# A change to a kernel

A Trainium2 kernel in raw Bass. Each change is traced through the code before it is run; then its result is given, and at the end why.

## The inputs

From the reference program:

~~~python
D_MODEL = 1024
BATCH = 1
SEQ = 128
DEPTH = 1
DEC_BATCH = 1
DEC_SEQ = 512
PAST_LEN = 128
GRID_W = 64
POOL_WIDTH = 512
POOL_GROUPS = 4
POOL_GROUP_DIM = POOL_WIDTH // POOL_GROUPS
POOL_WINDOWS = (2, 4, 8, 16)
N_RET_HEADS = 4
RET_DK = 128
RET_DV = 256
RET_QK_WIDTH = N_RET_HEADS * RET_DK
RET_V_WIDTH = N_RET_HEADS * RET_DV
IN_WIDTH = POOL_WIDTH + 2 * RET_QK_WIDTH + 2 * RET_V_WIDTH
RET_CHUNK = 128
N_BRANCHES = 2
N_EXPERTS = 16
EXPERT_FF = 2816
EC_CAPACITY_FACTOR = 2
ROPE_BASE = 10000.0
EPS = 1e-6
kernel_name = "hybrid_pool_retention_ec_moe_diffusion_step"
_drawn_inputs = setup_inputs
def setup_inputs(seed: int = 0) -> dict:
    key = jax.random.key(seed)
    ks = jax.random.split(key, 26)
    f32 = jnp.float32
    nrm = lambda k, shape, s: jax.random.normal(k, shape, f32) * s
    gamma0 = 1.0 - 2.0 ** (-5.0 - np.arange(N_RET_HEADS, dtype=np.float32))
    decay_init = jnp.asarray(np.log(-np.log(gamma0)).astype(np.float32))
    return {
        "x_prompt": nrm(ks[0], (BATCH, SEQ, D_MODEL), 1.0),
        "x_sample": nrm(ks[1], (DEC_BATCH, DEC_SEQ, D_MODEL), 1.0),
        "c": nrm(ks[2], (DEC_BATCH, D_MODEL), 1.0),
        "state_ret": nrm(ks[3], (DEC_BATCH, DEPTH, 2, N_RET_HEADS, RET_DK, RET_DV), 1.0),
        "c_ctx": nrm(ks[4], (D_MODEL,), 1.0),
        "w_ada": nrm(ks[5], (DEPTH, D_MODEL, 6 * D_MODEL), 0.5 * D_MODEL ** -0.5),
        "b_ada": nrm(ks[6], (DEPTH, 6 * D_MODEL), 0.02),
        "norm1_g": 1.0 + nrm(ks[7], (DEPTH, D_MODEL), 0.02),
        "w_in": nrm(ks[8], (DEPTH, D_MODEL, IN_WIDTH), D_MODEL ** -0.5),
        "w_pool": nrm(ks[9], (DEPTH, POOL_GROUPS, POOL_GROUP_DIM, POOL_GROUP_DIM), POOL_GROUP_DIM ** -0.5),
        "pool_scale": 1.0 + nrm(ks[10], (DEPTH, POOL_WIDTH), 0.02),
        "w_pool_out": nrm(ks[11], (DEPTH, POOL_WIDTH, D_MODEL), POOL_WIDTH ** -0.5),
        "ret_decay": decay_init[None, None, :] + nrm(ks[12], (DEPTH, 2, N_RET_HEADS), 0.05),
        "ret_gn_g": 1.0 + nrm(ks[13], (DEPTH, RET_V_WIDTH), 0.02),
        "w_ret_out": nrm(ks[14], (DEPTH, RET_V_WIDTH, D_MODEL), RET_V_WIDTH ** -0.5),
        "w_branch_gate": nrm(ks[15], (DEPTH, D_MODEL, N_BRANCHES * D_MODEL), D_MODEL ** -0.5),
        "b_branch_gate": nrm(ks[16], (DEPTH, N_BRANCHES * D_MODEL), 0.02),
        "w_out": nrm(ks[17], (DEPTH, D_MODEL, D_MODEL), D_MODEL ** -0.5),
        "norm2_g": 1.0 + nrm(ks[18], (DEPTH, D_MODEL), 0.02),
        "w_router": nrm(ks[19], (DEPTH, D_MODEL, N_EXPERTS), D_MODEL ** -0.5),
        "w_exp_gate": nrm(ks[20], (DEPTH, N_EXPERTS, D_MODEL, EXPERT_FF), D_MODEL ** -0.5),
        "w_exp_up": nrm(ks[21], (DEPTH, N_EXPERTS, D_MODEL, EXPERT_FF), D_MODEL ** -0.5),
        "w_exp_down": nrm(ks[22], (DEPTH, N_EXPERTS, EXPERT_FF, D_MODEL), EXPERT_FF ** -0.5),
        "final_norm_g": 1.0 + nrm(ks[23], (D_MODEL,), 0.02),
    }
def setup_inputs(seed=0):
    import zlib
    import numpy as np
    out = dict(_drawn_inputs(seed))
    spreads = {}
    factors = {'pool_scale': 8.0,
     'ret_gn_g': 8.0,
     'b_branch_gate': 8.0,
     'norm2_g': 8.0,
     'final_norm_g': 2.907}
    for name, (base, spread) in spreads.items():
        noise = np.random.default_rng([zlib.crc32(name.encode()), seed]).standard_normal(out[name].shape)
        drawn = base * np.exp(spread * noise) if base else spread * noise
        out[name] = __import__('jax').numpy.asarray(drawn.astype(out[name].dtype))
    for name, factor in factors.items():
        out[name] = (out[name] * factor).astype(out[name].dtype)
    return out
~~~

## The kernel

This version passes the check below. Parts that the changes do not touch are left out, as marked.

~~~python
import numpy as np
import concourse.bass as bass
from concourse import mybir
from contextlib import ExitStack
F32 = mybir.dt.float32
F32R = mybir.dt.float32r
I32 = mybir.dt.int32
U32 = mybir.dt.uint32
ALU = mybir.AluOpType
ACT = mybir.ActivationFunctionType
AX = mybir.AxisListType
P = 128
D = 1024
KT = D // P
L_S, L_P = 512, 128
NS = L_S // P
NT = NS + 1
T = L_S + L_P
HALF = T // 2
# ... lines 20 to 22 left out
DK = 128
DV = 256
NE = 16
FF = 2816
C_S, C_P = 2 * L_S // NE, 2 * L_P // NE
CAP = C_S + C_P
GRID_W = 64
EPS = 1e-6
WB = 2048
# ... lines 32 to 37 stand in the diff
CHUNKS = ((0, 512), (512, 1024), (1024, FH))
EB = 2 * FH
PER = 4
NB = 6 * PER
RAW_E = 2 * PER
SPLIT_E = 3
DOWN_AT, DOWN_N = (0, 3, 6, 9), (3, 3, 3, 2)
# ... lines 45 to 63 left out
    row, col = (tok // GRID_W).astype(np.float32), (tok % GRID_W).astype(np.float32)
# ... lines 65 to 75 left out
def trunk_blocks():
    ada = [("ada", b) for b in range(24)]
# ... lines 78 to 81 left out
BLOCKS = trunk_blocks()
INDEX = {b: n for n, b in enumerate(BLOCKS)}
QKV = BLOCKS[8:16]
BRANCH = BLOCKS[32:]
def acc_units():
    out = []
    out += [(("ada", b, 0), "act") for b in range(8)]
    for b in QKV:
        out += [(b + (lt,), "act") for lt in range(NT)]
    for h in range(H):
        out += [(("kvf", h, lt), "state") for lt in (0, 1, 2)] + [(("kvb", h, lt), "state") for lt in (3, 2, 1)]
        out += [(("kvf", h, 4), "dve"), (("kvb", h, 4), "dve")]
        for lt in range(NT + 1):
            if lt < NT:
                out.append((("sc", h, lt), "dve"))
            if lt:
                out.append((("o", h, lt - 1), "act"))
            if lt < 4:
                out.append((("ada", 8 + 4 * h + lt, 0), "act"))
# ... lines 101 to 109 stand in the diff
    return out
def tr_units():
    out = [(("vec", 0, 0), "act"), (("h", 0, 0), "h"), (("h", 0, 1), "h")]
    for b in QKV[:4]:
        for lt in range(NT):
# ... lines 115 to 120 left out
    for h in range(H):
        if h:
# ... lines 123 to 131 stand in the diff
    def __init__(self, units, banks):
        self.at = {u: i for i, (u, _) in enumerate(units)}
        self.engine = [e for _, e in units]
        self.banks = banks
        self.n = len(units)
    def bank(self, u):
        return self.banks[self.at[u] % len(self.banks)]
    def full(self, u):
        return self.at[u] + 1
    def previous(self, u):
# ... lines 142 to 146 left out
            n *= 4
        if self.engine[i] == "product":
# ... lines 149 to 154 stand in the diff
          w_router, w_exp_gate, w_exp_up, w_exp_down, final_norm_g, tables, y_prompt, y_sample, new_state):
    ctx = ExitStack()
    with ctx:
        base = 16512
        def at(name, offset, shape, dt=F32):
            return nc.alloc_sbuf_tensor_at(name, shape, dt, offset=base + offset)
        A, X, CC, RT, HT, M0 = 0, 45056, 65536, 116736, 141312, 174080
        act_hi, act_lo = at("act_hi", A, [P, KT, T], F32R), at("act_lo", A + 20480, [P, KT, T], F32R)
# ... lines 163 to 166 left out
        x2 = at("x2", X, [P, NT, D])
# ... lines 168 to 180 left out
        raw_t = at("raw_t", RT, [P, RAW_T, WB])
        wt_hi, wt_lo = at("wt_hi", HT, [P, SPLIT_T, WB], F32R), at("wt_lo", HT + 16384, [P, SPLIT_T, WB], F32R)
# ... lines 183 to 203 left out
        kpow = misc("kpow", [P, 2])
        edge = misc("edge", [P, 4, 16])
        mv = misc("mv", [P, NT, 2])
        small = misc("small", [P, 64])
        wr_sb = misc("wr_sb", [P, KT, NE])
        wp_sb = misc("wp_sb", [P, 4, P])
        dead = place[0]
# ... lines 211 to 223 left out
        rtmp = at("rtmp", dead + 6912, [P, 2, HALF])
        g1_b = at("g1_b", dead + 9472, [P, 2, D])
        gs2_b = at("gs2_b", dead + 17664, [P, 2, D])
        adar = at("adar", dead + 25856, [96, P])
        assert dead + 25856 + 512 <= 229344 - base
        raw_e = [at("raw_e0", CC, [P, PER * EB]), at("raw_e1", A, [P, PER * EB])]
# ... lines 230 to 258 stand in the diff
        ada_ps = bank[7]
        h2_dram = nc.dram_tensor("h2_scratch", (T, D), F32, kind="Internal").ap()
        acc_dram = nc.dram_tensor("acc_scratch", (T, D), F32, kind="Internal").ap()
        ada_dram = nc.dram_tensor("ada_scratch", (96, P), F32, kind="Internal").ap()
        def sem(name):
            return ctx.enter_context(nc.semaphore(name))
        s_x = [sem(f"s_x{i}") for i in range(NT)]
        s_cond, s_const, s_decay, s_s0 = sem("s_cond"), sem("s_const"), sem("s_decay"), [sem("s_s0a"), sem("s_s0b")]
        s_pow = sem("s_pow")
        w_landed = [sem(f"w_landed{i}") for i in range(RAW_T)]
        w_hi_done, w_lo_done, ada_done = sem("w_hi_done"), sem("w_lo_done"), sem("ada_done")
        acc_full = sem("acc_full")
        acc_read = {"act": sem("acc_read_act"), "dve": sem("acc_read_dve")}
        tr_full = sem("tr_full")
        tr_read = {"act": sem("tr_read_act"), "dve": sem("tr_read_dve")}
        s_scond, s_ada0, s_ada, s_gs = sem("s_scond"), sem("s_ada0"), sem("s_ada"), sem("s_gs")
        s_x2, s_fg = sem("s_x2done"), sem("s_fg")
        s_ms, s_sqrt, s_rstd, s_xn = sem("s_ms"), sem("s_sqrt"), sem("s_rstd"), sem("s_xn")
# ... lines 277 to 281 left out
        s_state, s_outst, s_stdma = sem("s_state"), sem("s_outst"), sem("s_stdma")
        s_mv, s_osq, s_on = sem("s_mv"), sem("s_osq"), sem("s_on")
        s_adar, s_adaw, s_bc = sem("s_adar"), sem("s_adaw"), sem("s_bc")
        s_gsil, s_gmul, s_ghi, s_glo = sem("s_gsil"), sem("s_gmul"), sem("s_ghi"), sem("s_glo")
        acc_read["state"], acc_read["product"] = s_state, s_gmul
        s_pool, s_pooled = sem("s_pool"), sem("s_pooled")
# ... lines 288 to 294 stand in the diff
        e_landed = [sem(f"e_landed{i}") for i in range(RAW_E)]
        e_hi, e_lo, e_used = sem("e_hi"), sem("e_lo"), sem("e_used")
        e_silu, e_hid, e_tr, e_tr_hi, e_tr_split = (sem(n) for n in ("e_silu", "e_hid", "e_tr", "e_tr_hi", "e_tr_split"))
        e_free = [sem(f"e_free{i}") for i in range(2)]
        s_hold = sem("s_hold")
        e_out, e_idx, e_gath, s_g2 = sem("e_out"), sem("e_idx"), sem("e_gath"), sem("s_g2")
        s_eps, s_fin, s_y, s_out = sem("s_eps"), [sem(f"s_fin{i}") for i in range(NT)], sem("s_y"), sem("s_out")
        block = ctx.enter_context(nc.Block())
        def x_dram(lt):
# ... lines 304 to 313 stand in the diff
        def wait_raw_free(eng, n):
            before = n - RAW_T
            if 0 <= before < WHOLE:
                eng.wait_ge(acc_full, ACC.full(("ada", before, 0)))
            elif before >= WHOLE:
                eng.wait_ge(w_lo_done, before - WHOLE + 1)
        def e_raw(n):
            return raw_e[n % RAW_E // PER][:, n % PER * EB:(n % PER + 1) * EB]
# ... lines 322 to 331 left out
        def _(sp):
# ... lines 333 to 367 left out
        def _(pool):
# ... lines 369 to 474 left out
            for cnd in range(2):
                pool.dma_start(sh2_b[cnd].rearrange("p (j q) -> p j q", j=8),
                               ada_row(3, cnd).to_broadcast([P, 8, P])).then_inc(s_sh2, 16)
            for y in range(24, 40):
                ct, f = divmod(y - 24, 2)
                pool.wait_ge(s_ghi, y + 1)
# ... lines 481 to 497 stand in the diff
            def hold():
                nc.gpsimd.tensor_tensor(small[:, 62:64], kpow[:], kpow[:], ALU.add).then_inc(s_hold, 1)
            def gather():
                pool.indirect_dma_start(x_rows[:], None, h2_dram, bass.IndirectOffsetOnAxis(idx_gather[:, 0:1], 0))\
                    .then_inc(e_gath, 16)
            def scatter():
                pool.indirect_dma_start(acc_dram, bass.IndirectOffsetOnAxis(idx_scatter[:, 0:1], 0), out_rows[:], None,
                                        compute_op=ALU.add).then_inc(s_acc, 16)
# ... lines 506 to 511 stand in the diff
                    pool.wait_ge(e_tr, NG * e + 2)
                    pool.wait_ge(s_hold, 2 * e + 1)
# ... lines 514 to 523 left out
        def qk_t(s, tr):
# ... lines 525 to 527 left out
            dst = (q_t if kind == "q" else k_t)[:, 2 * i:2 * i + 2, lt * P:(lt + 1) * P]
# ... lines 529 to 537 left out
        def _(act):
            steps = [0]
            def tick(ins):
                steps[0] += 1
                ins.then_inc(act_step, 1)
                act.wait_ge(act_step, steps[0])
            load_vectors(act, 4, 8)
            def split(m):
                if m >= len(BLOCKS):
                    return
# ... lines 548 to 555 stand in the diff
            def tr(u):
                act.wait_ge(tr_full, TR.full(u))
                return bank[TR.bank(u)]
            def decay_tables():
                act.wait_ge(s_decay, 16)
                nc.scalar.activation(lgam[:], lgam[:], ACT.Exp).then_inc(s_exp, 1)
# ... lines 562 to 652 left out
            for m in range(32, 52):
# ... lines 654 to 668 left out
                for cc in range(4 if kind == "po" else 2):
                    for f in range(2):
# ... lines 671 to 684 left out
                        elif kind in ("sr", "sp"):
# ... lines 686 to 689 left out
                            dst, b0 = (mix, 8) if kind == "sr" else (sig_p, 0)
                            nc.scalar.activation(dst[:, ct, span], src, ACT.Sigmoid, bias=bbg[:, b0 + ct:b0 + ct + 1])\
                              .then_inc(acc_read["act"], 1)
                        elif kind == "po":
                            ct = 4 * i + cc
                            z = 2 * ct + f
                            act.wait_ge(s_gmul, 24 + z + 1)
# ... lines 697 to 725 stand in the diff
                                     bank[2 + i][:, 0:4 * CAP].rearrange("p (a b) -> p a b", a=4), ACT.Copy).then_inc(e_tr_hi, 1)
            def hid_hi(e, g):
                act.wait_ge(e_tr, NG * e + 2 + g + 1)
                t0, n = FTH * (g // 2) + TILE_EDGE[g % 2], TILE_EDGE[g % 2 + 1] - TILE_EDGE[g % 2]
# ... lines 730 to 740 stand in the diff
                for n in range(NB):
                    if n in TR_AFTER:
# ... lines 743 to 745 left out
                    if n + SPLIT_E < NB:
# ... lines 747 to 749 left out
                    if n in (3, 11):
                        half = n // RAW_E
                        act.wait_ge(e_used, e * NB + n + 1 + SPLIT_E)
                        act.wait_ge(e_hid, 6 * e + 3 * half + 3)
                        for c, (c0, c1) in enumerate(CHUNKS):
                            nc.scalar.activation(silu_g[:, c0:c1], bank[c][0:CAP, 0:c1 - c0], ACT.Silu).then_inc(e_silu, 1)
# ... lines 756 to 766 stand in the diff
                nc.scalar.activation(y_sq[:, lt % 2, :], y_tile[:, lt, :], ACT.Square, accum_out=small[:, lt:lt + 1])\
                  .then_inc(act_step, 1)
# ... lines 769 to 772 left out
        def _(dve):
            steps = [0]
            def tick(ins):
                steps[0] += 1
                ins.then_inc(dve_step, 1)
                dve.wait_ge(dve_step, steps[0])
            def split(m):
                if m >= len(BLOCKS):
# ... lines 781 to 788 stand in the diff
            def tr(u):
                dve.wait_ge(tr_full, TR.full(u))
                return bank[TR.bank(u)]
            def decay_tables():
                dve.wait_ge(s_exp, 1)
                nc.vector.tensor_scalar(lgam[:], lgam[:], -1.0, None, ALU.mult).then_inc(s_lgam, 1)
# ... lines 795 to 934 left out
            for m in range(32, 52):
# ... lines 936 to 950 left out
                for cc in range(4 if kind == "po" else 2):
                    for f in range(2):
# ... lines 953 to 972 left out
                        elif kind == "po":
# ... lines 974 to 980 left out
                            nc.vector.tensor_tensor(rtmp[:, z % 2, :], src, sig_p[:, ct, span], ALU.mult)\
                              .then_inc(acc_read["dve"], 1)
                            dve.wait_ge(acc_read["dve"], DVE_READ[kind, i, cc, f])
                            nc.vector.tensor_tensor(rtmp[:, z % 2, :], rtmp[:, z % 2, :], mix[:, ct, span], ALU.add)\
                              .then_inc(s_gmul, 1)
                            z += 1
# ... lines 987 to 1056 stand in the diff
                    cur = aff_t[:, src, lo:lo + n]
                    tick(nc.vector.max(top_v[:, o], cur))
                    nc.vector.max_index(top_i[:, o], top_v[:, o], cur).then_inc(s_top, 1)
                    if r + 1 < cap // 8:
# ... lines 1061 to 1067 stand in the diff
            nc.vector.tensor_copy(idx_all[:], src[0:CAP, 0:NE]).then_inc(s_idx, 1)
            dve.wait_ge(s_idx, 1)
            nc.vector.tensor_copy(idx_gather[:], idx_all[:, 0:1]).then_inc(e_idx, 1)
            src = tr(("ga", 0, 0))
            nc.vector.tensor_copy(gate_all[:], src[0:CAP, 0:NE]).then_inc(s_idx, 1)
            dve.wait_ge(s_idx, 2)
            def x_lo(e, i):
                dve.wait_ge(e_tr_hi, NG * e + i + 1)
                nc.vector.tensor_tensor(xs_lo[:, 4 * i:4 * i + 4, :],
                                        bank[2 + i][:, 0:4 * CAP].rearrange("p (a b) -> p a b", a=4),
                                        xs_hi[:, 4 * i:4 * i + 4, :].bitcast(F32), ALU.subtract).then_inc(e_tr_split, 1)
            def hid_lo(e, g):
                dve.wait_ge(e_tr_hi, NG * e + 2 + g + 1)
                t0, n = FTH * (g // 2) + TILE_EDGE[g % 2], TILE_EDGE[g % 2 + 1] - TILE_EDGE[g % 2]
# ... lines 1082 to 1093 stand in the diff
            def expert(e, last):
                if not last:
                    dve.wait_ge(e_gath, 16 * e + 16)
                    nc.vector.tensor_copy(idx_gather[:], idx_all[:, bass.ds(e + 1, 1)]).then_inc(e_idx, 1)
                for n in range(NB):
# ... lines 1099 to 1106 left out
                    if n == 13:
                        dve.wait_ge(s_acc, 16 * NT + 16 * e)
                        col = slice(e, e + 1) if isinstance(e, int) else bass.ds(e, 1)
# ... lines 1110 to 1137 left out
        def _(pe):
            mm = nc.tensor.matmul
            def acc(u):
                before = ACC.previous(u)
                if before:
                    pe.wait_ge(acc_read[before[0]], before[1])
                return bank[ACC.bank(u)]
            def tr(u):
                before = TR.previous(u)
                if before:
                    pe.wait_ge(tr_read[before[0]], before[1])
                return bank[TR.bank(u)]
            def transpose(dst, src):
                n = src.shape[0]
                return nc.tensor.transpose(dst, src, ident[0:n, 0:n])
# ... lines 1153 to 1179 left out
            def by_tokens(b, hi, lo, after=None):
                m = INDEX[b]
                pe.wait_ge(w_lo_done, m - WHOLE + 1)
                wh = wt_hi[:, m % SPLIT_T, :].rearrange("p (k f) -> p k f", k=KT)
                wl = wt_lo[:, m % SPLIT_T, :].rearrange("p (k f) -> p k f", k=KT)
                for lt in range(NT):
                    if b == ("q", 0):
                        if lt + 1 < NT:
                            h_transpose(lt + 1)
                        pe.wait_ge(s_hlo, 2 * lt + 2)
                    o = acc(b + (lt,))[:, 0:256]
                    sl = slice(lt * P, (lt + 1) * P)
                    pairs = [pr for k in range(KT) for pr in ((hi[:, k, sl], wh[:, k, :]), (lo[:, k, sl], wh[:, k, :]),
                                                               (hi[:, k, sl], wl[:, k, :]))]
                    three(o, pairs, 3 * KT).then_inc(acc_full, 1)
                    if after:
                        after(lt)
                return m
# ... lines 1198 to 1261 left out
            for h in range(H):
# ... lines 1263 to 1270 left out
                for lt in range(NT + 1):
# ... lines 1272 to 1274 left out
                    if lt:
# ... lines 1276 to 1279 left out
                        if t < NS:
                            mm(o, qf[:, t, :], s0[:, h % 2, 0, :] if t == 0 else states[:, t - 1, :], start=False, stop=False)
                            ins = mm(o, qb[:, t, :], s0[:, h % 2, 1, :] if t == 3 else states[:, 3 + 2 - t, :],
# ... lines 1283 to 1290 left out
            for m in range(32, 52):
# ... lines 1292 to 1295 left out
                if b == ("sp", 0):
                    pe.wait_ge(s_pooled, 1)
                    pe.wait_ge(s_const, 16 * N_CONST)
                    for g in range(4):
                        for f in range(2):
                            mm(acc(("pg", g, f))[:, 0:HALF], wp_sb[:, g, :], pooled[:, g, f * HALF:(f + 1) * HALF],
                               start=True, stop=True).then_inc(acc_full, 1)
                if b == ("po", 0):
                    pe.wait_ge(s_glo, 24)
                hi, lo = {"ro": (ret_hi, ret_lo), "po": (py_hi, py_lo)}.get(kind, (act_hi, act_lo))
                by_channels(b, hi, lo, 4 if kind == "po" else KT, 512 if kind == "po" else 256)
                if b == ("g", 0):
# ... lines 1308 to 1349 stand in the diff
            def x_group(e, i):
                pe.wait_ge(e_gath, 16 * e + 16)
                for a in range(4):
                    k = 4 * i + a
                    ins = transpose(bank[2 + i][:, a * CAP:(a + 1) * CAP], x_rows[:, k * P:(k + 1) * P])
                ins.then_inc(e_tr, 1)
            def hid_group(e, g):
# ... lines 1357 to 1362 left out
                for i in range(n):
                    ins = transpose(bank[HID_BANK[g]][:, i * CAP:(i + 1) * CAP], hid[:, (t0 + i) * P:(t0 + i + 1) * P])
# ... lines 1365 to 1414 left out
HID_BANK = (6, 7, 0, 1)
TR_AFTER = {8: 0, 9: 1, 16: 2, 17: 3}
X_AFTER = {18: 0, 19: 1}
N_CONST = 6
N_VEC = 108
def _counts(units, engine):
    out, n = {}, 0
    for u, e in units:
        if e == engine:
# ... lines 1424 to 1430 stand in the diff
ACT_READ_U = [ACT_READ["u", g // 2, g % 2, 1] for g in range(4)]
ACT_READ_O = {(h, lt): ACT_READ["o", h, lt] for h in range(H) for lt in range(NT)}
ACT_READ_G = [ACT_READ["g", z // 4, z // 2 % 2, z % 2] for z in range(16)]
ACT_READ_SR = ACT_READ["sr", 3, 1, 1]
# ... lines 1435 to 1441 stand in the diff
        "w_router", "w_exp_gate", "w_exp_up", "w_exp_down", "final_norm_g"]
_OUTS = [(1, L_P, D), (1, L_S, D), (1, 1, 2, H, DK, DV)]
# ... lines 1444 to 1459 left out
~~~

## The check

Each version is built for the chip and then run in the instruction-level simulator with its race detector on. The run must end, and the outputs must be finite and agree with the reference within bounds. A version can fail by a data race, a semaphore race, a deadlock, NaN or inf, wrong values, a read of memory that it has not written, or a refusal by the build. The simulator fills memory that was never written with NaN and refuses most reads of bytes that still belong to an earlier tile. The race detector takes semaphore waits and drains, with what follows from them, as order. Queue order serves between TensorE's matmuls and transposes, except in the row-tile case below; on another engine it does not order a compute instruction's write after an earlier compute instruction's read, whatever the distance. It also counts as data races, when nothing orders them, two engines on one PSUM bank and 32-partition quadrant, reads included; two matmuls from different row tiles of one tiling mode into one bank and quadrant; and two Pool instructions in which different Q7 cores both read or both write the same 16 partitions, the cores being counted from each operand's start partition. A wait on an engine's compute instruction covers its earlier compute instructions. Most reads of SBUF or PSUM bytes last written under another tensor's name are refused, padding included.

## Change 1, to the kernel above

~~~diff
--- before.py
+++ after.py
@@ -32,6 +32,7 @@
 RAW_T = 3
 SPLIT_T = 2
 WHOLE = 8
+ORDER = (4, 0, 1, 2, 3)
 FT = FF // P
 FTH = FT // 2
 FH = FF // 2
@@ -101,9 +102,7 @@
     for b in BRANCH:
         if b == ("sp", 0):
             out += [(("pg", g, f), "product") for g in range(4) for f in range(2)]
-        if b[0] == "wo":
-            out += [(b + (lt,), "dve") for lt in range(NT)]
-        else:
+        if b[0] != "wo":
             engine = "act" if b[0] in ("g", "u", "sr", "sp") else "dve"
             n = 4 if b[0] == "po" else 2
             out += [(b + (c, f), engine) for c in range(n) for f in range(2)]
@@ -123,9 +122,11 @@
             out += [(("on", h - 1, lt), "act") for lt in range(NT)]
     out += [(("ada", 0, 0), "act")]
     out += [(("on", H - 1, lt), "act") for lt in range(NT)]
-    for lt in range(NT):
+    for lt in ORDER:
         out += [(("h2", lt, 0), "act"), (("h2", lt, 1), "act")]
-    out += [(("af", 0, 0), "act"), (("af", 1, 0), "act")]
+        if lt == ORDER[2]:
+            out += [(("af", 1, 0), "act")]
+    out += [(("af", 0, 0), "act")]
     out += [(("ix", 0, 0), "dve"), (("ga", 0, 0), "dve")]
     return out
 class Plan:
@@ -149,6 +150,10 @@
             n += 16
         return self.engine[i], n
 ACC = Plan(acc_units(), (0, 1, 2, 3, 4))
+LAST_IN = {ACC.banks[i % 5]: i for i in range(ACC.n - 5, ACC.n)}
+OLDEST = sorted(LAST_IN, key=lambda b: LAST_IN[b])
+WO_BANKS = ((7, OLDEST[0]), (OLDEST[1], OLDEST[2]), (OLDEST[3], OLDEST[4]))
+LG_BANK = OLDEST[3]
 TR = Plan(tr_units(), (5, 6))
 def build(nc, x_prompt, x_sample, c, state_ret, c_ctx, w_ada, b_ada, norm1_g, w_in, w_pool, pool_scale,
           w_pool_out, ret_decay, ret_gn_g, w_ret_out, w_branch_gate, b_branch_gate, w_out, norm2_g,
@@ -230,29 +235,31 @@
         SP0 = CC + 45056
         we_hi = [at(f"we_hi{i}", SP0 + o, [P, EB], F32R) for i, o in enumerate((0, 22528, 45056))]
         we_lo = [at(f"we_lo{i}", o, [P, EB], F32R) for i, o in enumerate((SP0 + 11264, SP0 + 33792, X))]
-        h2 = at("h2", SP0 + 22528, [P, 3, D])
-        x2_sq = at("x2_sq", SP0 + 11264, [P, D])
-        h2_t = at("h2_t", HT + 8192, [P, 2, D])
+        wo_hi = [wt_hi[:, 0, :], wt_hi[:, 1, :], at("wo_hi2", CC, [P, WB], F32R)[:], at("wo_hi3", CC + 40960, [P, WB], F32R)[:]]
+        wo_lo = [wt_lo[:, 0, :], wt_lo[:, 1, :], at("wo_lo2", CC + 8192, [P, WB], F32R)[:],
+                 at("wo_lo3", CC + 24576, [P, WB], F32R)[:]]
+        r_tmp = [at("r_tmp0", CC + 49152, [P, 512]), at("r_tmp1", dead + 4096, [P, 512])]
+        x2_sq = at("x2_sq", RT, [P, D])
+        h2_t = at("h2_t", RT + 8192, [P, 2, D])
+        h2 = at("h2", RT + 16384, [P, 2, D])
         sh2_b = [at("sh2_sample", dead + 26400, [P, D]), at("sh2_prompt", dead, [P, D])]
-        lg_t = at("lg_t", HT + 16384, [NE, T])
-        aff = at("aff", HT + 18944, [P, NT, NE])
-        aff_t = at("aff_t", HT + 19264, [NE, 2, T])
-        top_v = at("top_v", HT + 24384, [NE, CAP])
-        top_i = at("top_i", HT + 24704, [NE, CAP], U32)
-        top_f = at("top_f", HT + 25024, [NE, CAP])
-        assert HT + 25344 <= SP0 + 56320 and SP0 + 56320 == HT + 25600
+        aff_t = at("aff_t", dead + 4096, [NE, 2, T])
+        aff = at("aff", dead + 30496, [P, NT, NE])
+        top_v = at("top_v", dead + 30816, [NE, CAP])
+        top_i = at("top_i", dead + 31136, [NE, CAP], U32)
+        top_f = at("top_f", dead + 31456, [NE, CAP])
         hd_hi, hd_lo = at("hd_hi", HT + 25600, [P, FT, CAP], F32R), at("hd_lo", dead, [P, FT, CAP], F32R)
         x_rows, out_rows = at("x_rows", X + 11264, [CAP, D]), at("out_rows", X + 15360, [CAP, D])
         silu_g, hid = at("silu_g", dead + 7040, [CAP, FH]), at("hid", dead + 12672, [CAP, FH])
         g2_rows = at("g2_rows", dead + 18304, [CAP, D])
         xs_hi, xs_lo = at("xs_hi", dead + 22400, [P, KT, CAP], F32R), at("xs_lo", dead + 24960, [P, KT, CAP], F32R)
         fg_b = at("fg_b", dead + 27520, [P, D])
-        idx_all = at("idx_all", dead + 31616, [CAP, NE], I32)
-        gate_all = at("gate_all", dead + 31680, [CAP, NE])
-        gate_cur = at("gate_cur", dead + 31744, [CAP, 1])
-        idx_gather = at("idx_gather", dead + 31776, [CAP, 1], I32)
-        idx_scatter = at("idx_scatter", dead + 31808, [CAP, 1], I32)
-        assert dead + 31840 <= 229344 - base, dead
+        idx_all = at("idx_all", dead + 31776, [CAP, NE], I32)
+        gate_all = at("gate_all", dead + 31840, [CAP, NE])
+        gate_cur = at("gate_cur", dead + 31904, [CAP, 1])
+        idx_gather = at("idx_gather", dead + 31936, [CAP, 1], I32)
+        idx_scatter = at("idx_scatter", dead + 31968, [CAP, 1], I32)
+        assert dead + 32000 <= 229344 - base, dead
         y_tile = at("y_tile", CC, [P, NT, D])
         y_sq = at("y_sq", CC + 20480, [P, 2, D])
         bank = [ctx.enter_context(nc.psum_tensor(f"bank{i}", [P, 512], F32)) for i in range(8)]
@@ -288,7 +295,8 @@
         s_x2in = [sem(f"s_x2in{i}") for i in range(NT)]
         s_mixfree = sem("s_mixfree")
         dve_step, act_step = sem("dve_step"), sem("act_step")
-        s_sh2, s_lg, s_lgt, s_lg_rows = sem("s_sh2"), sem("s_lg"), sem("s_lgt"), sem("s_lg_rows")
+        s_sh2, s_lg = sem("s_sh2"), sem("s_lg")
+        wo_full, wo_read = sem("wo_full"), sem("wo_read")
         s_h2, s_h2w, s_acc = sem("s_h2"), [sem(f"s_h2w{i}") for i in range(NT)], sem("s_acc")
         s_rmax, s_rexp, s_aff = sem("s_rmax"), sem("s_rexp"), sem("s_aff")
         s_top, s_idx = sem("s_top"), sem("s_idx")
@@ -304,10 +312,12 @@
             return x_sample[0, lt * P:(lt + 1) * P, :] if lt < NS else x_prompt[0]
         def w_source(b):
             kind, i = b
-            col = {"ada": 0, "u": 0, "q": 512, "k": 1024, "v": 1536, "g": 2560, "sr": D, "ro": 0, "sp": 0, "wo": 0}
-            mat = {"ada": w_ada, "sr": w_branch_gate, "sp": w_branch_gate, "ro": w_ret_out, "wo": w_out}
+            col = {"ada": 0, "u": 0, "q": 512, "k": 1024, "v": 1536, "g": 2560, "sr": D, "ro": 0, "sp": 0}
+            mat = {"ada": w_ada, "sr": w_branch_gate, "sp": w_branch_gate, "ro": w_ret_out}
             if kind == "po":
                 return w_pool_out[0, :, i * 512:(i + 1) * 512].rearrange("(k p) f -> p k f", p=P), 512
+            if kind == "wo":
+                return w_out[0, 256 * i:256 * (i + 1), :].rearrange("(k p) f -> p k f", p=P), D
             m = mat.get(kind, w_in)
             o = col[kind] + 256 * i
             return m[0, :, o:o + 256].rearrange("(k p) f -> p k f", p=P), 256
@@ -481,17 +491,16 @@
                 nc.gpsimd.tensor_tensor(act_lo[:, ct, f * HALF:(f + 1) * HALF], rtmp[:, y % 2, :],
                                         act_hi[:, ct, f * HALF:(f + 1) * HALF].bitcast(F32), ALU.subtract).then_inc(s_glo, 1)
             pool.wait_ge(s_mixfree, 1)
-            for lt in range(NT):
+            for lt in ORDER:
                 pool.dma_start(x2[:, lt, :], x_dram(lt)).then_inc(s_x2in[lt], 16)
-            for lt in range(NT):
-                pool.wait_ge(s_h2, lt + 1)
+            for i, lt in enumerate(ORDER):
+                pool.wait_ge(s_h2, 2 * i + 2)
                 pool.dma_start(acc_dram[lt * P:(lt + 1) * P, :], x2[:, lt, :]).then_inc(s_acc, 16)
-                pool.dma_start(h2_dram[lt * P:(lt + 1) * P, :], h2[:, lt % 3, :]).then_inc(s_h2w[lt], 16)
+                pool.dma_start(h2_dram[lt * P:(lt + 1) * P, :], h2[:, i % 2, :]).then_inc(s_h2w[lt], 16)
             pool.wait_ge(s_acc, 16 * NT)
             for lt in range(NT):
                 pool.wait_ge(s_h2w[lt], 16)
-            pool.wait_ge(tr_full, TR.full(("h2", NT - 1, 1)))
-            pool.dma_start(fg_b[:], final_norm_g.rearrange("(a n) -> a n", a=1).to_broadcast([P, D])).then_inc(s_fg, 16)
+            pool.wait_ge(tr_full, TR.full(("h2", ORDER[-1], 1)))
             for cnd, lo, n in ((0, 0, C_S), (1, C_S, C_P)):
                 pool.dma_start(g2_rows[lo:lo + n, :].rearrange("p (j q) -> p j q", j=8),
                                ada_row(5, cnd).to_broadcast([n, 8, P])).then_inc(s_g2, 16)
@@ -506,6 +515,8 @@
             pool.wait_ge(e_idx, 1)
             hold()
             gather()
+            pool.wait_ge(s_idx, 2)
+            pool.dma_start(fg_b[:], final_norm_g.rearrange("(a n) -> a n", a=1).to_broadcast([P, D])).then_inc(s_fg, 16)
             def expert(e, last):
                 if not last:
                     pool.wait_ge(e_idx, 2 * e + 2)
@@ -548,8 +559,9 @@
                 n = m
                 act.wait_ge(w_landed[n % RAW_T], 16 * (n // RAW_T + 1))
                 if m >= WHOLE + SPLIT_T:
-                    act.wait_ge(acc_full, LAST_UNIT[BLOCKS[m - SPLIT_T]])
-                nc.scalar.activation(wt_hi[:, m % SPLIT_T, :], raw_t[:, n % RAW_T, :], ACT.Copy).then_inc(w_hi_done, 1)
+                    act.wait_ge(acc_full, LAST_UNIT[BLOCKS[min(m - SPLIT_T, INDEX["po", 1])]])
+                dst = wo_hi[m - INDEX["wo", 0]] if m >= INDEX["wo", 0] else wt_hi[:, m % SPLIT_T, :]
+                nc.scalar.activation(dst, raw_t[:, n % RAW_T, :], ACT.Copy).then_inc(w_hi_done, 1)
             def acc(u):
                 act.wait_ge(acc_full, ACC.full(u))
                 return bank[ACC.bank(u)]
@@ -697,29 +709,44 @@
                             nc.scalar.activation(act_hi[:, ct, span], rtmp[:, z % 2, :], ACT.Copy).then_inc(s_ghi, 1)
             for m in range(52, 56):
                 split(m + 1)
-            for lt in range(NT):
-                act.wait_ge(s_x2, 3 * NT + lt + 1)
-                tick(nc.scalar.activation(x2_sq[:], x2[:, lt, :], ACT.Square, accum_out=small[:, lt:lt + 1]))
-                act.wait_ge(s_rstd, 3 + lt)
-                nc.scalar.activation(small[:, 16 + lt:17 + lt], small[:, 8 + lt:9 + lt], ACT.Sqrt).then_inc(s_sqrt, 1)
             def e_split(e, n):
                 act.wait_ge(e_landed[n % RAW_E], 16 * (NB // RAW_E) * e + 16 * (n // RAW_E + 1))
                 act.wait_ge(e_used, e * NB + n + 1)
                 nc.scalar.activation(we_hi[n % SPLIT_E][:], e_raw(n), ACT.Copy).then_inc(e_hi, 1)
-            for lt in range(NT):
-                for i in range(2):
-                    if lt >= 2 and i == 0:
-                        act.wait_ge(s_lg, lt - 1)
-                    src = tr(("h2", lt, i))
-                    nc.scalar.activation(h2_t[:, lt % 2, i * 512:(i + 1) * 512], src[:, :], ACT.Copy)\
+            def norm_root(i):
+                lt = ORDER[i]
+                act.wait_ge(s_x2, 2 * i + 2)
+                tick(nc.scalar.activation(x2_sq[:], x2[:, lt, :], ACT.Square, accum_out=small[:, lt:lt + 1]))
+                nc.scalar.activation(small[:, 16 + lt:17 + lt], small[:, lt:lt + 1], ACT.Sqrt, bias=small[:, 46:47],
+                                     scale=1.0 / D).then_inc(s_sqrt, 1)
+            def h2_to_t(i):
+                if i >= 2:
+                    act.wait_ge(s_lg, i - 1)
+                for j in range(2):
+                    src = tr(("h2", ORDER[i], j))
+                    nc.scalar.activation(h2_t[:, i % 2, j * 512:(j + 1) * 512], src[:, :], ACT.Copy)\
                       .then_inc(tr_read["act"], 1)
-                if lt == 1:
-                    e_split(0, 0)
-            act.wait_ge(s_rmax, 1)
-            nc.scalar.activation(aff[:], aff[:], ACT.Exp).then_inc(s_rexp, 1)
-            for i, n in ((0, L_S), (1, L_P)):
+            def exp_aff(group, lo, n):
+                act.wait_ge(s_rmax, group + 1)
+                nc.scalar.activation(aff[:, lo:lo + n, :], aff[:, lo:lo + n, :], ACT.Exp).then_inc(s_rexp, 1)
+            def aff_to_t(i, n):
                 src = tr(("af", i, 0))
                 nc.scalar.activation(aff_t[:, 0, i * L_S:i * L_S + n], src[0:NE, 0:n], ACT.Copy).then_inc(tr_read["act"], 1)
+            act.wait_ge(s_eps, 1)
+            norm_root(0)
+            norm_root(1)
+            h2_to_t(0)
+            norm_root(2)
+            h2_to_t(1)
+            exp_aff(0, NS, 1)
+            h2_to_t(2)
+            aff_to_t(1, L_P)
+            norm_root(3)
+            h2_to_t(3)
+            norm_root(4)
+            h2_to_t(4)
+            exp_aff(1, 0, NS)
+            aff_to_t(0, L_S)
             def x_hi(e, i):
                 act.wait_ge(e_tr, NG * e + i + 1)
                 nc.scalar.activation(xs_hi[:, 4 * i:4 * i + 4, :],
@@ -730,11 +757,12 @@
                 nc.scalar.activation(hd_hi[:, t0:t0 + n, :],
                                      bank[HID_BANK[g]][:, 0:n * CAP].rearrange("p (a b) -> p a b", a=n), ACT.Copy)\
                   .then_inc(e_tr_hi, 1)
+            e_split(0, 0)
             for lt in range(NT):
                 act.wait_ge(s_h2w[lt], 16)
             e_split(0, 1)
+            e_split(0, 2)
             act.wait_ge(s_idx, 2)
-            e_split(0, 2)
             x_hi(0, 0)
             x_hi(0, 1)
             def expert(e, last):
@@ -756,11 +784,10 @@
             with act.Fori(0, NE - 1) as e:
                 expert(e, False)
             expert(NE - 1, True)
-            act.wait_ge(s_eps, 1)
-            nc.scalar.activation(small[:, 60:61], small[:, 50:51], ACT.Sqrt).then_inc(s_sqrt, 1)
+            nc.scalar.activation(small[:, 60:61], small[:, 46:47], ACT.Sqrt).then_inc(s_sqrt, 1)
             def root(lt):
                 act.wait_ge(act_step, NT + lt + 1)
-                nc.scalar.activation(small[:, 16 + lt:17 + lt], small[:, lt:lt + 1], ACT.Sqrt, bias=small[:, 50:51],
+                nc.scalar.activation(small[:, 16 + lt:17 + lt], small[:, lt:lt + 1], ACT.Sqrt, bias=small[:, 46:47],
                                      scale=1.0 / D).then_inc(s_sqrt, 1)
             for lt in range(NT):
                 act.wait_ge(s_fin[lt], 16)
@@ -781,8 +808,9 @@
                     return
                 n = m
                 dve.wait_ge(w_hi_done, m - WHOLE + 1)
-                nc.vector.tensor_tensor(wt_lo[:, m % SPLIT_T, :], raw_t[:, n % RAW_T, :],
-                                        wt_hi[:, m % SPLIT_T, :].bitcast(F32), ALU.subtract).then_inc(w_lo_done, 1)
+                j = m - INDEX["wo", 0]
+                lo, hi = (wo_lo[j], wo_hi[j]) if j >= 0 else (wt_lo[:, m % SPLIT_T, :], wt_hi[:, m % SPLIT_T, :])
+                nc.vector.tensor_tensor(lo, raw_t[:, n % RAW_T, :], hi.bitcast(F32), ALU.subtract).then_inc(w_lo_done, 1)
             def acc(u):
                 dve.wait_ge(acc_full, ACC.full(u))
                 return bank[ACC.bank(u)]
@@ -987,70 +1015,53 @@
             dve.wait_ge(s_glo, z)
             nc.vector.tensor_copy(small[:, 61:62], kpow[:, 0:1]).then_inc(s_mixfree, 1)
             nc.vector.tensor_copy(small[:, 59:60], kpow[:, 0:1]).then_inc(e_lo, RAW_E)
-            nc.vector.tensor_copy(small[:, 60:61], kpow[:, 0:1]).then_inc(e_free[0], 1)
+            nc.vector.memset(small[:, 46:47], EPS).then_inc(s_eps, 1)
+            for i in range(1, 4):
+                split(INDEX["wo", i])
             dve.wait_ge(s_bc, 64)
-            def residual(i, lt):
+            def residual(i):
+                lt = ORDER[i]
                 cnd = int(lt == NS)
-                cs = slice(i * 256, (i + 1) * 256)
-                src = acc(("wo", i, lt))[:, 0:256]
+                dve.wait_ge(s_x2in[lt], 16)
+                for c in range(2):
+                    n = 2 * i + c
+                    cs = slice(c * 512, (c + 1) * 512)
+                    dve.wait_ge(wo_full, n + 1)
+                    if n >= 2:
+                        dve.wait_ge(s_x2, n - 1)
+                    nc.vector.tensor_tensor(r_tmp[c][:], bank[WO_BANKS[i % 3][c]][:, :], g1_b[:, cnd, cs], ALU.mult)\
+                      .then_inc(wo_read, 1)
+                    dve.wait_ge(wo_read, n + 1)
+                    nc.vector.tensor_tensor(x2[:, lt, cs], x2[:, lt, cs], r_tmp[c][:], ALU.add).then_inc(s_x2, 1)
+            def second_norm(i):
+                lt = ORDER[i]
+                cnd = int(lt == NS)
+                dve.wait_ge(s_sqrt, 2 + i)
+                tick(nc.vector.reciprocal(small[:, 24 + lt:25 + lt], small[:, 16 + lt:17 + lt]))
+                if i >= 2:
+                    dve.wait_ge(s_h2w[ORDER[i - 2]], 16)
+                    dve.wait_ge(tr_full, TR.full(("h2", ORDER[i - 2], 1)))
                 if i == 0:
-                    dve.wait_ge(s_x2in[lt], 16)
-                tmp = rtmp[:, (NT * i + lt) % 2, 0:256]
-                if NT * i + lt >= 2:
-                    dve.wait_ge(s_x2, NT * i + lt - 1)
-                nc.vector.tensor_tensor(tmp, src, g1_b[:, cnd, cs], ALU.mult).then_inc(acc_read["dve"], 1)
-                dve.wait_ge(acc_read["dve"], DVE_READ["wo", i, lt])
-                nc.vector.tensor_tensor(x2[:, lt, cs], x2[:, lt, cs], tmp, ALU.add).then_inc(s_x2, 1)
-            def mean_square(lt):
-                dve.wait_ge(act_step, lt + 1)
-                nc.vector.tensor_scalar(small[:, 8 + lt:9 + lt], small[:, lt:lt + 1], 1.0 / D, EPS, ALU.mult, ALU.add)\
-                  .then_inc(s_rstd, 1)
-            def second_norm(lt):
-                cnd = int(lt == NS)
-                dve.wait_ge(s_sqrt, 2 + lt)
-                tick(nc.vector.reciprocal(small[:, 24 + lt:25 + lt], small[:, 16 + lt:17 + lt]))
-                if lt >= 3:
-                    dve.wait_ge(s_h2w[lt - 3], 16)
-                    dve.wait_ge(tr_full, TR.full(("h2", lt - 3, 1)))
-                tick(nc.vector.scalar_tensor_tensor(out=h2[:, lt % 3, :], in0=x2[:, lt, :], scalar=small[:, 24 + lt:25 + lt],
-                                                    in1=gs2_b[:, cnd, :], op0=ALU.mult, op1=ALU.mult))
-                if lt == 0:
                     dve.wait_ge(s_sh2, 32)
-                nc.vector.tensor_tensor(h2[:, lt % 3, :], h2[:, lt % 3, :], sh2_b[cnd][:], ALU.add).then_inc(s_h2, 1)
-            for i in range(4):
-                split(52 + i + 1)
-                for lt in range(NT):
-                    residual(i, lt)
-                    if i == 3 and lt >= 2:
-                        second_norm(lt - 2)
-                    if i == 3 and lt >= 1:
-                        mean_square(lt - 1)
-            mean_square(NT - 1)
-            second_norm(NT - 2)
-            second_norm(NT - 1)
-            def e_split(e, n):
-                dve.wait_ge(e_hi, e * NB + n + 1)
-                nc.vector.tensor_tensor(we_lo[n % SPLIT_E][:], e_raw(n), we_hi[n % SPLIT_E][:].bitcast(F32), ALU.subtract)\
-                  .then_inc(e_lo, 1)
-            dve.wait_ge(s_h2, NT)
-            for lt in range(NT):
-                dve.wait_ge(s_lg, lt + 1)
-                nc.vector.tensor_copy(lg_t[:, lt * P:(lt + 1) * P], bank[lt][0:NE, 0:P]).then_inc(s_lgt, 1)
-                if lt == 1:
-                    e_split(0, 0)
-            dve.wait_ge(s_lg, NT + 1)
-            nc.vector.tensor_copy(aff[:], bank[7][:, 0:NT * NE].rearrange("p (a b) -> p a b", a=NT)).then_inc(s_lg_rows, 1)
-            dve.wait_ge(s_lg_rows, 1)
-            tick(nc.vector.reduce_max(small[:, 48:48 + NT], aff[:], AX.X))
-            nc.vector.tensor_tensor(aff[:], aff[:], small[:, 48:48 + NT].unsqueeze(2).to_broadcast([P, NT, NE]),
-                                    ALU.subtract).then_inc(s_rmax, 1)
-            dve.wait_ge(s_rexp, 1)
-            tick(nc.vector.reduce_sum(small[:, 48:48 + NT], aff[:], AX.X))
-            tick(nc.vector.reciprocal(small[:, 40:40 + NT], small[:, 48:48 + NT]))
-            nc.vector.tensor_tensor(aff[:], aff[:], small[:, 40:40 + NT].unsqueeze(2).to_broadcast([P, NT, NE]),
-                                    ALU.mult).then_inc(s_aff, 1)
-            dve.wait_ge(tr_read["act"], TR_READ_AF)
-            for lo, n, cap, c0 in ((0, L_S, C_S, 0), (L_S, L_P, C_P, C_S)):
+                for c in range(2):
+                    cs = slice(c * 512, (c + 1) * 512)
+                    tick(nc.vector.scalar_tensor_tensor(out=h2[:, i % 2, cs], in0=x2[:, lt, cs],
+                                                        scalar=small[:, 24 + lt:25 + lt], in1=gs2_b[:, cnd, cs],
+                                                        op0=ALU.mult, op1=ALU.mult))
+                    nc.vector.tensor_tensor(h2[:, i % 2, cs], h2[:, i % 2, cs], sh2_b[cnd][:, cs], ALU.add).then_inc(s_h2, 1)
+            def softmax(group, lo, n):
+                dve.wait_ge(s_lg, 1 if group == 0 else NT)
+                lg = bank[LG_BANK][:, lo * NE:(lo + n) * NE].rearrange("p (a b) -> p a b", a=n)
+                rows = aff[:, lo:lo + n, :]
+                a, b = small[:, 48 + lo:48 + lo + n], small[:, 40 + lo:40 + lo + n]
+                tick(nc.vector.reduce_max(a, lg, AX.X))
+                nc.vector.tensor_tensor(rows, lg, a.unsqueeze(2).to_broadcast([P, n, NE]), ALU.subtract).then_inc(s_rmax, 1)
+                dve.wait_ge(s_rexp, group + 1)
+                tick(nc.vector.reduce_sum(a, rows, AX.X))
+                tick(nc.vector.reciprocal(b, a))
+                nc.vector.tensor_tensor(rows, rows, b.unsqueeze(2).to_broadcast([P, n, NE]), ALU.mult).then_inc(s_aff, 1)
+            def top_k(group, lo, n, cap, c0):
+                dve.wait_ge(tr_read["act"], TR_ACT["af", group, 0])
                 src = 0
                 for r in range(cap // 8):
                     o = slice(c0 + 8 * r, c0 + 8 * r + 8)
@@ -1061,7 +1072,25 @@
                         tick(nc.vector.match_replace(out=aff_t[:, 1 - src, lo:lo + n], in_to_replace=top_v[:, o],
                                                      in_values=cur, imm_value=-1.0))
                         src = 1 - src
+            residual(0)
+            residual(1)
+            second_norm(0)
+            second_norm(1)
+            residual(2)
+            second_norm(2)
+            softmax(0, NS, 1)
+            residual(3)
+            second_norm(3)
+            top_k(1, L_S, L_P, C_P, C_S)
+            residual(4)
+            second_norm(4)
+            softmax(1, 0, NS)
+            top_k(0, 0, L_S, C_S, 0)
             dve.wait_ge(s_top, CAP // 8)
+            def e_split(e, n):
+                dve.wait_ge(e_hi, e * NB + n + 1)
+                nc.vector.tensor_tensor(we_lo[n % SPLIT_E][:], e_raw(n), we_hi[n % SPLIT_E][:].bitcast(F32), ALU.subtract)\
+                  .then_inc(e_lo, 1)
             tick(nc.vector.tensor_copy(top_f[:], top_i[:]))
             nc.vector.tensor_scalar(top_f[:, C_S:CAP], top_f[:, C_S:CAP], float(L_S), None, ALU.add).then_inc(s_top, 1)
             src = tr(("ix", 0, 0))
@@ -1082,12 +1111,12 @@
                 nc.vector.tensor_tensor(hd_lo[:, t0:t0 + n, :],
                                         bank[HID_BANK[g]][:, 0:n * CAP].rearrange("p (a b) -> p a b", a=n),
                                         hd_hi[:, t0:t0 + n, :].bitcast(F32), ALU.subtract).then_inc(e_tr_split, 1)
+            e_split(0, 0)
             e_split(0, 1)
             x_lo(0, 0)
             x_lo(0, 1)
             dve.wait_ge(s_acc, 16 * NT)
             e_split(0, 2)
-            nc.vector.memset(small[:, 50:51], EPS).then_inc(s_eps, 1)
             nc.vector.tensor_copy(small[:, 58:59], kpow[:, 0:1]).then_inc(e_hid, 3)
             nc.vector.tensor_copy(small[:, 57:58], kpow[:, 0:1]).then_inc(e_out, 2)
             dve.wait_ge(s_g2, 32)
@@ -1308,42 +1337,89 @@
                     pe.wait_ge(s_ada, 1)
                     transpose(tr(("ada", 0, 0))[0:96, 0:P], ada_t[:].rearrange("p a b -> p (a b)")).then_inc(tr_full, 1)
                     on_transpose(H - 1)
-            pe.wait_ge(s_glo, 40)
-            for i in range(4):
-                by_tokens(("wo", i), act_hi, act_lo)
-            def h2_transpose(lt):
-                pe.wait_ge(s_h2, lt + 1)
-                for i in range(2):
-                    o = tr(("h2", lt, i))
+            def wo_banks(i):
+                for c in range(2):
+                    b = WO_BANKS[i % 3][c]
+                    if i >= 3:
+                        pe.wait_ge(wo_read, 2 * (i - 3) + c + 1)
+                    elif b in LAST_IN:
+                        pe.wait_ge(acc_read["dve"], DVE_READ[ACC_UNITS[LAST_IN[b]]])
+            def wo_mm(i, j, c, kk, z):
+                k = 2 * j + kk
+                sl = slice(ORDER[i] * P, (ORDER[i] + 1) * P)
+                a = (act_hi, act_lo, act_hi)[z][:, k, sl]
+                w = (wo_hi, wo_hi, wo_lo)[z][j][:, kk * D + c * 512:kk * D + (c + 1) * 512]
+                return mm(bank[WO_BANKS[i % 3][c]][:, :], a, w, start=k == 0 and z == 0, stop=k == KT - 1 and z == 2)
+            def wo_chunk(i, c):
+                for j in range(4):
+                    for kk in range(2):
+                        for z in range(3):
+                            ins = wo_mm(i, j, c, kk, z)
+                ins.then_inc(wo_full, 1)
+            def h2_transpose(i):
+                lt = ORDER[i]
+                for j in range(2):
+                    pe.wait_ge(s_h2, 2 * i + j + 1)
+                    o = tr(("h2", lt, j))
                     for a in range(4):
-                        k = 4 * i + a
-                        ins = transpose(o[:, a * P:(a + 1) * P], h2[:, lt % 3, k * P:(k + 1) * P])
-                        if k == 0 and lt == 0:
-                            ins.then_inc(e_used, SPLIT_E)
-                        if k == 1 and lt == 0:
-                            ins.then_inc(e_free[1], 1)
+                        k = 4 * j + a
+                        ins = transpose(o[:, a * P:(a + 1) * P], h2[:, i % 2, k * P:(k + 1) * P])
                     ins.then_inc(tr_full, 1)
-            h2_transpose(0)
-            pe.wait_ge(acc_read["dve"], DVE_READ["wo", 3, NT - 1])
-            pe.wait_ge(s_const, 16 * N_CONST)
-            for lt in range(NT):
-                if lt + 1 < NT:
-                    h2_transpose(lt + 1)
+            def router(i):
+                lt = ORDER[i]
                 pe.wait_ge(tr_read["act"], TR_READ_H2[lt])
                 for k in range(KT):
-                    ins = mm(bank[lt][0:NE, 0:P], wr_sb[:, k, :], h2_t[:, lt % 2, k * P:(k + 1) * P],
+                    ins = mm(bank[LG_BANK][:, lt * NE:(lt + 1) * NE], h2_t[:, i % 2, k * P:(k + 1) * P], wr_sb[:, k, :],
                              start=k == 0, stop=k == KT - 1)
+                    if i == 3 and k == 0:
+                        ins.then_inc(e_free[0], 1)
+                    if i == 3 and k == 1:
+                        ins.then_inc(e_free[1], 1)
+                    if i == 3 and k == 2:
+                        ins.then_inc(e_used, SPLIT_E)
                 ins.then_inc(s_lg, 1)
-            pe.wait_ge(s_lgt, NT)
-            for lt in range(NT):
-                ins = transpose(bank[7][:, lt * NE:(lt + 1) * NE], lg_t[:, lt * P:(lt + 1) * P])
-            ins.then_inc(s_lg, 1)
-            pe.wait_ge(s_aff, 1)
-            for i, tiles in ((0, range(NS)), (1, (NS,))):
-                o = tr(("af", i, 0))
+            def aff_transpose(group, tiles):
+                pe.wait_ge(s_aff, 2 - group)
+                o = tr(("af", group, 0))
                 for lt in tiles:
                     ins = transpose(o[0:NE, (lt % NS) * P:(lt % NS + 1) * P], aff[:, lt, :])
                 ins.then_inc(tr_full, 1)
+            for j in range(4):
+                pe.wait_ge(w_lo_done, INDEX["wo", j] - WHOLE + 1)
+                for i in range(2):
+                    if j == 0:
+                        wo_banks(i)
+                    for kk in range(2):
+                        if i == 0:
+                            pe.wait_ge(s_glo, 24 + 2 * (2 * j + kk + 1))
+                        for z in range(3):
+                            for c in range(2):
+                                ins = wo_mm(i, j, c, kk, z)
+                                if j == 3 and kk == 1 and z == 2:
+                                    ins.then_inc(wo_full, 1)
+            pe.wait_ge(s_const, 16 * N_CONST)
+            wo_banks(2)
+            wo_chunk(2, 0)
+            wo_chunk(2, 1)
+            h2_transpose(0)
+            wo_banks(3)
+            wo_chunk(3, 0)
+            pe.wait_ge(wo_read, 6)
+            router(0)
+            h2_transpose(1)
+            wo_chunk(3, 1)
+            router(1)
+            h2_transpose(2)
+            aff_transpose(1, (NS,))
+            wo_banks(4)
+            wo_chunk(4, 0)
+            router(2)
+            h2_transpose(3)
+            wo_chunk(4, 1)
+            router(3)
+            h2_transpose(4)
+            router(4)
+            aff_transpose(0, range(NS))
             pe.wait_ge(s_top, CAP // 8 + 1)
             transpose(tr(("ix", 0, 0))[0:CAP, 0:NE], top_f[:]).then_inc(tr_full, 1)
             transpose(tr(("ga", 0, 0))[0:CAP, 0:NE], top_v[:]).then_inc(tr_full, 1)
@@ -1424,7 +1500,8 @@
             n += 1
             out[u] = n
     return out
-LAST_UNIT = {b: max(ACC.full(u) for u in ACC.at if u[:2] == b and len(u) > 2) for b in BLOCKS}
+LAST_UNIT = {b: max(ACC.full(u) for u in ACC.at if u[:2] == b and len(u) > 2) for b in BLOCKS if b[0] != "wo"}
+ACC_UNITS = [u for u, _ in acc_units()]
 ACT_READ = _counts(acc_units(), "act")
 DVE_READ = _counts(acc_units(), "dve")
 TR_ACT = _counts(tr_units(), "act")
@@ -1435,7 +1512,6 @@
 ACT_READ_SP = ACT_READ["sp", 3, 1, 1]
 DVE_READ_RO = DVE_READ["ro", 3, 1, 1]
 TR_READ_ON = [TR_ACT["on", h, NT - 1] for h in range(H)]
-TR_READ_AF = TR_ACT["af", 1, 0]
 TR_READ_H2 = [TR_ACT["h2", lt, 1] for lt in range(NT)]
 _INS = ["x_prompt", "x_sample", "c", "state_ret", "c_ctx", "w_ada", "b_ada", "norm1_g", "w_in", "w_pool", "pool_scale",
         "w_pool_out", "ret_decay", "ret_gn_g", "w_ret_out", "w_branch_gate", "b_branch_gate", "w_out", "norm2_g",
~~~

### Trace

1. Hunks in order.
- `ORDER = (4,0,1,2,3)` is added. The "wo" units leave ACC. `af 1` moves between h2 units.
- `LAST_IN`, `OLDEST`, `WO_BANKS` and `LG_BANK` are added.
- SBUF: `wo_hi`/`wo_lo` 2 and 3 and `r_tmp0` go into CC. `r_tmp1`, `aff_t`, `aff` and `top_*` go into dead. `x2_sq`, `h2_t` and `h2` go into RT. The idx/gate buffers move up 160 bytes.
- Semaphores: `wo_full` and `wo_read` are new; `s_lgt` and `s_lg_rows` are gone.
- `w_source` loads row blocks for wo.
- Pool: stores follow ORDER on `s_h2`, and `fg_b` is loaded after `s_idx`.
- ACT: split targets change, and `norm_root`, `h2_to_t`, `exp_aff` and `aff_to_t` are interleaved. The eps column becomes 46.
- DVE: residual in 512 columns, per-group softmax and top_k.
- PE: wo runs by token tile. The router puts tokens on partitions in `LG_BANK`. `e_free` and `e_used` move to `router(3)`.

2. TR order. The units run h2 4, 0, 1, af 1, h2 2, 3, af 0, ix, ga. PE issues `h2_transpose(0..2)`, `aff_transpose(1)`, `h2_transpose(3)`, `(4)`, `aff_transpose(0)`. ACT reads in that same order. The unit numbers agree on both sides.

3. wo banks. The last five ACC units are po units, all "dve" (two po blocks of 8). For a bank in `LAST_IN`, PE waits `acc_read["dve"]` at that unit's DVE_READ. Tile i=3 reuses (7, O0) after `wo_read` 1 and 2. Tile i=4 reuses (O1, O2) after 3 and 4. `LG_BANK` is O3, which held i=2, c=0 (n=4), and `pe.wait_ge(wo_read, 6)` precedes `router(0)`. The handover from residual to router is covered.

4. Do wo splits overwrite live CC bytes? `wo_hi2` is 65536..73728, `wo_lo2` 73728..81920, `wo_lo3` 90112..98304 and `wo_hi3` 106496..114688. ACT reaches `split(54)` after `act.wait_ge(s_gmul, 24 + z + 1)` up to 40 and after `acc_full` of the last po unit. This covers DVE's reads of `mix` and `sig_p` and PE's reads of the po operands. The other CC tensors are in left-out lines.

5. RT reuse. `x2_sq` is 116736..120832, in raw slot 0 (block 54). `h2_t` is slot 1 (blocks 52, 55) and `h2` is slot 2 (block 53). DVE issues all wo splits before the residuals, and ACT waits `s_x2` 2 before writing `x2_sq`. A wait covers the earlier DVE instructions, so raw reads precede these writes.

6. Is raw_e0 (65536..110592) refilled too early? Its release is now in `router(3)` on PE, after `wo_chunk(4,1)`. All wo matmuls precede it on that queue, and by the skill page on TensorE matmuls complete in program order. raw_e1 over act_hi/act_lo has the same cover.

7. Dead overlaps. `r_tmp1` is dead+4096..6144 and `aff_t` is dead+4096..9216. `aff_to_t(1)` writes columns 512:640 of plane 0, bytes 6144..6656, and match_replace writes plane 1, bytes 8704..9216. `residual(4)` writes `r_tmp1` after that without touching them. `aff_to_t(0)` writes 4096..6144 only after `s_aff` 2 through PE, which follows `residual(4)`. `fg_b` (27520..31616) overlays aff and the top buffers, but waits `s_idx` 2, which follows their last uses. The space limit needs dead ≤ 180832; the misc total is left out, so that sum cannot be formed.

8. Counters. `s_sqrt` 2+i and the five ACT ticks keep the old totals. Column 46 is outside 40:45 and 48:53, and `act.wait_ge(s_eps, 1)` precedes its first use. h2 slot i%2 is freed by `s_h2w[ORDER[i-2]]` and `tr_full`.

9. Expert buffers. `we_hi0` (110592..121856) crosses `r_tmp0` and `x2_sq`. ACT writes it after `s_x2` 10. `we_lo0` crosses `h2_t`, and DVE has waited `s_lg` 5. `we_hi1` crosses `h2`, after the `s_h2w` waits.

10. Deadlock run. PE issues chunks of tile 2, then `h2_transpose(0)`, which needs `second_norm(0)`, which needs residual 0 and 1; `wo_full` is already 4. `residual(2)` has `wo_full` 6 and gives `wo_read` 6, so `router(0)` proceeds. `second_norm(2)` needs `s_sqrt` 4, which ACT gives after `h2_to_t(0)`. `softmax(0)` needs `s_lg` 1. `aff_transpose(1)` needs `s_aff` 1, and ACT's `exp_aff(0)` is already past `h2_to_t(1)`. No cycle appears.

11. Are the readers of `LG_BANK` apart from its writers? All five routers write `bank[LG_BANK][:, lt*NE:(lt+1)*NE]` on all 128 partitions, hence all four quadrants. `softmax(0, NS, 1)` waits `s_lg` 1, that is `router(0)`, and then reads columns 64:80 of that bank twice: `reduce_max(a, lg)` and the subtract with in0 `lg`. After `router(0)` PE issues `h2_transpose(1)`, `wo_chunk(3, 1)` and `router(1)`, which writes columns 0:16 of the same bank.

12. What could put `router(1)` after the DVE reads? `h2_transpose(1)` waits `s_h2` 3 and 4 from `second_norm(1)`, before softmax in DVE order. Its `tr()` waits are for earlier ACT reads. `wo_chunk(3,1)` rests on `wo_read` 2. `router(1)` waits `tr_read["act"]` for tile 0, which ACT raises in `h2_to_t(1)`, before `exp_aff(0)` waits `s_rmax`. None depends on the softmax reads. The first such wait is `aff_transpose(1)` on `s_aff` 1, which comes after `router(1)`.

13. What could put the DVE reads after `router(1)`? Only `s_lg` ≥ 2 or a later event would do so. DVE has `s_lg` 1, `s_sqrt` 4 (ACT before `h2_to_t(1)`), `s_h2w[4]` and `tr_full` of tile 4. None follows `router(1)`. The pair is unordered in both directions.

14. Disjoint columns do not help. The skill page on PSUM says that a TensorE write with a VectorE read in the same bank and quadrant collides even at disjoint columns. The removed code copied the logits from separate banks and read bank 7 only after `s_lg` NT+1.

15. Other routers: `router(2)` follows `aff_transpose(1)`, which waits `s_aff` 1 and covers the reads. `softmax(1)` waits `s_lg` 5, after which no router remains. Only `router(1)` is exposed.

16. Weighing: the waits do not order `router(1)` against the reads of `softmax(0)` on one bank, whatever the timing. The unseen space total and dead layout are only possible risks. A data race on `LG_BANK` is the forecast.

Verdict before the run: it fails with a data race (chance of passing: 6 in 100).

### Result

The version failed with a data race.

~~~text
PsumBankConflict: PSUM bank conflict (core 0): PE WRITE(bank0) and the earlier DVE READ(bank0) both use PSUM bank 0, partitions 0-31, and nothing orders them: the earlier instruction is DVE instruction #423 and engine PE is only synchronized with DVE instructions through #416.
Prior Instruction I-2817 : DVE TensorTensor wait:S[dve_step]>=104 out=[dt.float32@aff_132_set+64:[[80, 128], [1, 16]]] in=[dt.float32@bank0_set+64:[[512, 128], [1, 16]], dt.float32@small_91_set+52:[[64, 128], [1, 1], [0, 16]]] op=AluOpType.subtract  update:S[s_rmax]++1
Current Instruction I-7408 :  PE Matmult wait:S[tr_read_act]>=46 out=[dt.float32@bank0_set:[[512, 128], [1, 16]]] in=[dt.float32@wr_sb_92_set:[[128, 128], [1, 16]], dt.float32@h2_t_127_set+1024:[[2048, 128], [1, 128]]] start_tensor_calc=True stop_tensor_calc=False tile_size=(128, 128) tile_position=(0, 0) 
~~~

## Trying a fix

Steps 11 to 13 found this: `bank0` is `LG_BANK`, I-2817 (DVE #423) is the subtract of `softmax(0, NS, 1)`, and I-7408 is the first matmul of `router(1)`. PE knows DVE only through #416, the end of `residual(2)`. PE must wait for that subtract, which raises `s_rmax`.

~~~diff
--- before.py
+++ after.py
@@ -1409,4 +1409,5 @@
             h2_transpose(1)
             wo_chunk(3, 1)
+            pe.wait_ge(s_rmax, 1)
             router(1)
             h2_transpose(2)
~~~

`s_rmax` 1 covers both bank reads of `softmax(0)`. DVE reaches them on `s_lg` 1, `wo_full` 6 and `s_sqrt` 4, none of which needs `router(1)`, so no cycle appears. The second increment follows `s_lg` 5 and hence the new wait, so the count is safe. Later routers and `softmax(1)` are already ordered. What remains is a fault this one hid: the left-out dead layout or the expert buffers. Chance of passing: 83 in 100.

The patched version passed the check.

The run confirms that one wait for `s_rmax` 1 orders `router(1)` after both bank reads of `softmax(0, NS, 1)`, and that no later fault shows in the check; the patched version was not run on a chip. It cures the fault and keeps the layout. Given up is the overlap of `router(1)` with `second_norm(2)` and those reads. Moving `router(1)` behind `aff_transpose(1, (NS,))`, which already waits `s_aff` 1, would be another place; it was not run.

## Why change 1 failed

The deciding rule is in the check's list and in the Trainium skill's page on PSUM: two engines in one bank and quadrant collide, even at disjoint columns. That page reports an error status and mostly wrong read data on trn2, so a chip run whose accesses overlap would be harmed (not run). Before the change, each tile's logits had their own bank, and bank 7 was read only when PE had finished writing it.

The trace in hindsight. Steps 11 to 13 decided it and hold: same bank, disjoint columns, and no wait in either direction.

Steps 4 and 7 rested on left-out lines for the other CC tensors and the value of `dead`. The patched version keeps these layouts and passes, which settles both for the check.

To carry over. When work on one PSUM bank is split into parts that are consumed early, check that the accesses of any two engines to that bank and quadrant are ordered, directly or through other waits, even where the columns are disjoint. Here the wait for `s_rmax` 1 puts the later TensorE write after the VectorE reads.
